# A change to a kernel

A Trainium2 kernel in raw Bass. Each change is traced through the code before it is run; then its result is given, and at the end why.

## The inputs

From the reference program:

~~~python
D_MODEL = 1024
BATCH = 1
SEQ = 2048
DEPTH = 1
DEC_BATCH = 8
DEC_SEQ = 4
PAST_LEN = 2048
PAGE_SIZE = 128
HEAD_DIM = 64
N_ATTN_HEADS = 8
ATTN_WIDTH = N_ATTN_HEADS * HEAD_DIM
CONV_WIDTH = D_MODEL - ATTN_WIDTH
CONV_KERNEL = 31
CONV_HIST = CONV_KERNEL - 1
IN_WIDTH = 3 * ATTN_WIDTH + 2 * CONV_WIDTH
DILATED_PATTERNS = ((128, 1), (512, 4), (2048, 16))
WINDOW_MAX = max(w for w, _ in DILATED_PATTERNS)
NUM_BUCKETS = 32
MAX_DISTANCE = WINDOW_MAX
D_FF = 4 * D_MODEL
N_MOD = 6
EPS = 1e-6
kernel_name = "hybrid_dilated_attn_conformer_conv_step"
_drawn_inputs = setup_inputs
def setup_inputs(seed: int = 0) -> dict:
    key = jax.random.key(seed)
    ks = jax.random.split(key, 24)
    f32 = jnp.float32
    winc = min(WINDOW_MAX, PAST_LEN)
    nrm = lambda k, shape, s: s * jax.random.normal(k, shape, f32)
    return {
        "x_prompt": nrm(ks[0], (BATCH, SEQ, D_MODEL), 1.0),
        "x_sample": nrm(ks[1], (DEC_BATCH, DEC_SEQ, D_MODEL), 1.0),
        "cache_k": nrm(ks[2], (DEPTH, DEC_BATCH, winc, N_ATTN_HEADS, HEAD_DIM), 1.0),
        "cache_v": nrm(ks[3], (DEPTH, DEC_BATCH, winc, N_ATTN_HEADS, HEAD_DIM), 1.0),
        "state_conv": nrm(ks[4], (DEPTH, DEC_BATCH, CONV_HIST, CONV_WIDTH), 0.5),
        "c_prompt": nrm(ks[5], (BATCH, D_MODEL), 1.0),
        "c_sample": nrm(ks[6], (DEC_BATCH, D_MODEL), 1.0),
        "rel_bias": nrm(ks[7], (NUM_BUCKETS, N_ATTN_HEADS), 0.5),
        "norm1_g": 1.0 + nrm(ks[8], (DEPTH, D_MODEL), 0.02),
        "norm2_g": 1.0 + nrm(ks[9], (DEPTH, D_MODEL), 0.02),
        "w_ada": nrm(ks[10], (DEPTH, D_MODEL, N_MOD * D_MODEL), 0.5 * D_MODEL ** -0.5),
        "b_ada": nrm(ks[11], (DEPTH, N_MOD * D_MODEL), 0.02),
        "w_in": nrm(ks[12], (DEPTH, D_MODEL, IN_WIDTH), D_MODEL ** -0.5),
        "q_norm_g": 1.0 + nrm(ks[13], (DEPTH, HEAD_DIM), 0.02),
        "k_norm_g": 1.0 + nrm(ks[14], (DEPTH, HEAD_DIM), 0.02),
        "conv_dw": nrm(ks[15], (DEPTH, CONV_KERNEL, CONV_WIDTH), CONV_KERNEL ** -0.5),
        "conv_dw_b": nrm(ks[16], (DEPTH, CONV_WIDTH), 0.02),
        "conv_ln_g": 1.0 + nrm(ks[17], (DEPTH, CONV_WIDTH), 0.02),
        "conv_ln_b": nrm(ks[18], (DEPTH, CONV_WIDTH), 0.02),
        "w_pw2": nrm(ks[19], (DEPTH, CONV_WIDTH, CONV_WIDTH), CONV_WIDTH ** -0.5),
        "w_o": nrm(ks[20], (DEPTH, D_MODEL, D_MODEL), D_MODEL ** -0.5),
        "w_ff1": nrm(ks[21], (DEPTH, D_MODEL, D_FF), D_MODEL ** -0.5),
        "w_ff2": nrm(ks[22], (DEPTH, D_FF, D_MODEL), D_FF ** -0.5),
    }
def setup_inputs(seed=0):
    import zlib
    import numpy as np
    out = dict(_drawn_inputs(seed))
    spreads = {}
    factors = {'rel_bias': 4.233,
     'norm1_g': 2.864,
     'norm2_g': 6.217,
     'q_norm_g': 30.769,
     'k_norm_g': 8.587,
     'conv_dw_b': 8.0,
     'conv_ln_g': 27.521,
     'conv_ln_b': 70.684}
    for name, (base, spread) in spreads.items():
        noise = np.random.default_rng([zlib.crc32(name.encode()), seed]).standard_normal(out[name].shape)
        drawn = base * np.exp(spread * noise) if base else spread * noise
        out[name] = jnp.asarray(drawn.astype(out[name].dtype))
    for name, factor in factors.items():
        out[name] = (out[name] * factor).astype(out[name].dtype)
    return out
~~~

## The kernel

This version passes the check below. Parts that the changes do not touch are left out, as marked.

~~~python
from contextlib import ExitStack
import numpy as np
import concourse.bass as bass
from concourse import mybir
F32 = mybir.dt.float32
F32R = mybir.dt.float32r
U32 = mybir.dt.uint32
I32 = mybir.dt.int32
ALU = mybir.AluOpType
ACT = mybir.ActivationFunctionType
AX = mybir.AxisListType
P = 128
# ... lines 13 to 15 left out
NT = SEQ // P
# ... lines 17 to 19 left out
H, DH = 8, 64
# ... lines 21 to 28 left out
NB = 128
PATTERNS = ((128, 1), (512, 4), (2048, 16))
BUCKETS = 32
MAXD = 2048
EPS = 1e-6
NEG = -1.0e30
# ... lines 35 to 38 left out
SKEYS = 4 * P + DS
# ... lines 40 to 42 left out
def rel_bucket(dist):
    exact = BUCKETS // 2
    df = np.maximum(dist, 1).astype(np.float32)
    scale = np.float32(np.log(MAXD / exact))
# ... lines 47 to 76 left out
def build(nc, I, O):
# ... lines 78 to 95 left out
    with whole:
# ... lines 97 to 104 left out
        def keep(name, shape, dt=F32):
            return whole.enter_context(nc.sbuf_tensor(name, shape, dt))
        ident = keep("ident", [P, P])
# ... lines 108 to 162 left out
        with conv:
# ... lines 164 to 215 left out
            QC = 256
# ... lines 217 to 225 left out
            z_ps = [front.enter_context(nc.psum_tensor(f"vu_z_ps{i}", [P, 512], F32)) for i in range(4)]
            def first_product(pe, k, c, hi, lo):
                z, cols = z_ps[c][:], slice(c * 512, (c + 1) * 512)
# ... lines 229 to 233 left out
            with ExitStack() as st:
                def sb(name, shape, dt=F32):
                    return st.enter_context(nc.sbuf_tensor(name, shape, dt))
                def ps(name, shape, dt=F32):
                    return st.enter_context(nc.psum_tensor(name, shape, dt))
# ... lines 239 to 290 left out
                with nc.Block() as block:
                    @block.gpsimd
                    def _(pool):
                        pool.memset(ident[:], 0.0).then_inc(id_zero, 1)
# ... lines 295 to 299 left out
                        for g in range(3, NTB):
                            cols = table_cols(g)
                            pool.wait_ge(tb_done, g + 1)
                            pool.dma_start(sbias_d[:, cols], biasS[:, g % 2, 0:cols.stop - cols.start]).then_inc(ps_out[g % 2], 16)
# ... lines 304 to 335 left out
                    def _(act):
# ... lines 337 to 355 left out
                        def part_copy(n):
# ... lines 357 to 359 left out
                            act.activation(part0[:, n % 2], mod_ps[n % 2], ACT.Copy).then_inc(part_d, 1)
                        def split_w(k):
                            act.wait_ge(w_ld[k % WS], 16 * (k // WS + 1))
                            act.activation(w_hi[:, k], w_raw[k % WS], ACT.Copy).then_inc(w_hid, 1)
                        def square(i):
# ... lines 365 to 370 left out
                            act.activation(x_nrm[i], x_in[:, i], ACT.Square, accum_out=ssq[:, i:i + 1]).then_inc(sq_done, 1)
                        def norm_x(i):
                            act.wait_ge(rs_done, i + 1)
                            act.wait_ge(sq_done, i + 1)
                            act.activation(x_nrm[i], x_in[:, i], ACT.Copy, scale=rstd1[:, i:i + 1]).then_inc(x_nrmd, 1)
                        def modulate(i):
# ... lines 377 to 381 left out
                            for j in range(KT):
                                ins = act.activation(h_full[:, j, :], xt_of(i, j), ACT.Identity,
                                                     bias=modT[:, M_SH1 + j, 8:9], scale=gain1[:, j, 8:9])
                            ins.then_inc(h_done, 1)
                        def split_h(i):
                            act.wait_ge(h_done, i + 1)
                            act.activation(last_hi[:, i], h_full[:], ACT.Copy).then_inc(hi_done, 1)
# ... lines 389 to 407 left out
                    def _(pe):
# ... lines 409 to 435 left out
                        pe.transpose(vec_ps[:, 128:128 + TAPS * CC], taps[:], ident[0:TAPS * CC, 0:TAPS * CC]).then_inc(vec_pe, 1)
                        def table(g):
# ... lines 438 to 443 left out
                            else:
                                cols = table_cols(g)
# ... lines 446 to 477 left out
                    def _(v):
# ... lines 479 to 499 left out
                        def table(g):
# ... lines 501 to 503 left out
                            else:
                                cols = table_cols(g)
# ... lines 506 to 550 left out
            with ExitStack() as st:
                def sb(name, shape, dt=F32):
                    return st.enter_context(nc.sbuf_tensor("vu_" + name, shape, dt))
                def ps(name, shape, dt=F32):
                    return st.enter_context(nc.psum_tensor("vu_" + name, shape, dt))
# ... lines 556 to 564 left out
                part = sb("part", [P, QC])
# ... lines 566 to 582 left out
                with nc.Block() as block:
                    @block.sync
                    def _(sp):
# ... lines 586 to 596 left out
                        def store_h(i):
# ... lines 598 to 601 left out
                            for part, tile in ((0, h_hi), (1, h_lo)):
                                sp.dma_start(hs_d[i, part, :, :, 0:n], tile[:, i % 2, :, 0:n].bitcast(F32)).then_inc(hs_out[i % 2], 16)
# ... lines 604 to 657 left out
                    def _(act):
                        def square(i):
                            n = rows_of(i)
                            act.wait_ge(x_ld[i % 2], 16 * (i // 2))
                            act.activation(x_nrm[0:n], x_in[0:n, i % 2], ACT.Square, accum_out=ssq[0:n, i:i + 1]).then_inc(sq_done, 1)
# ... lines 663 to 669 left out
                        def norm_x(i):
# ... lines 671 to 676 left out
                            act.activation(x_nrm[0:n], x_in[0:n, i % 2], ACT.Copy, scale=rstd1[0:n, i:i + 1]).then_inc(x_nrmd, 1)
                        def modulate(i):
# ... lines 679 to 681 left out
                            for k in range(KT):
                                ins = act.activation(h_full[:, k, :], xt_ps[:, k, :], ACT.Identity,
                                                     bias=modT[:, M_SH1 + k, 8:9], scale=gain1[:, k, 8:9])
                            ins.then_inc(h_done, 1)
                        def split_hi(i):
# ... lines 687 to 691 left out
                            act.activation(h_hi[:, i % 2, :, 0:n], h_full[:, :, 0:n], ACT.Copy).then_inc(hi_done, 1)
                        def outputs(i):
# ... lines 694 to 697 left out
                            act.activation(v_sb[0:n, i % 2], z_ps[(3 * i) % 4][0:n], ACT.Copy).then_inc(v_done, 1)
# ... lines 699 to 708 left out
                        for i in range(NT + 1):
# ... lines 710 to 719 left out
                            if i < NQ:
# ... lines 721 to 723 left out
                                act.activation(part[:], q_ps[:, 0:QC], ACT.Copy).then_inc(part_d, 1)
# ... lines 725 to 814 left out
                    def _(pe):
# ... lines 816 to 823 left out
                        def products(i, columns):
                            n = rows_of(i)
                            pe.wait_ge(lo_done, i + 1)
                            for c in columns:
# ... lines 828 to 831 left out
                                for k in range(KT):
                                    hi, lo = h_hi[:, i % 2, k, 0:n], h_lo[:, i % 2, k, 0:n]
                                    cols = slice(c * 512, (c + 1) * 512)
# ... lines 835 to 925 left out
            with ExitStack() as st:
                def sb(name, shape, dt=F32):
                    return st.enter_context(nc.sbuf_tensor("qk_" + name, shape, dt))
                def ps(name, shape, dt=F32):
                    return st.enter_context(nc.psum_tensor("qk_" + name, shape, dt))
# ... lines 931 to 955 left out
                sqr_done, red_done, z_free, nrm_done, t_pe, t_done = (
# ... lines 957 to 964 left out
                with nc.Block() as block:
                    @block.sync
                    def _(sp):
                        def load_h(u):
                            if u >= HB:
                                sp.wait_ge(z_pe, 2 * (u - HB + 1))
                            for part, tile in ((0, h_hi), (1, h_lo)):
                                sp.dma_start(tile[u % HB].bitcast(F32), hs_d[tile_at[u], part]).then_inc(h_ld[u % HB], 16)
# ... lines 973 to 1026 left out
                    def _(act):
                        def turned_queries(u):
# ... lines 1029 to 1033 left out
                            act.wait_ge(t_pe, 2 * u + 1)
# ... lines 1035 to 1039 left out
                        def turned_keys(u):
# ... lines 1041 to 1043 left out
                            act.wait_ge(t_pe, 2 * u + 2)
                            if c0:
                                act.activation(first_k[:, i * P:(i + 1) * P], t_ps[:, 1, 0], ACT.Copy)
                            act.activation(qkT[:, u % 2, 1, c0:4, 0:n], t_ps[:, 1, c0:4, 0:n], ACT.Copy).then_inc(t_done, 1)
# ... lines 1048 to 1056 left out
                        def scaled(u, heads=range(2 * H)):
                            n = rows_of(tile_at[u])
                            act.wait_ge(rs_done, u + 1 + heads.start // H)
                            if u >= 2:
                                act.wait_ge(t_pe, 2 * (u - 1))
# ... lines 1062 to 1066 left out
                        for k in range(KT):
                            act.wait_ge(qk_w_ld[k % 4], 16 * (k // 4 + 1))
                            act.activation(w_hi[:, k], w_ring4[:, k % 4], ACT.Copy).then_inc(w_hid, 1)
# ... lines 1070 to 1087 left out
                    def _(v):
# ... lines 1089 to 1100 left out
                        def half_norms(half):
                            heads = slice(half * H, (half + 1) * H)
# ... lines 1103 to 1141 left out
                    def _(pe):
                        def products(u, columns=range(2)):
# ... lines 1144 to 1146 left out
                            for c in columns:
# ... lines 1148 to 1150 left out
                                for k in range(KT):
# ... lines 1152 to 1154 left out
                                    cols = slice(c * 512, (c + 1) * 512)
                                    pe.matmul(z, hi, w_hi[:, k, cols], start=k == 0, stop=False)
                                    pe.matmul(z, hi, w_lo[:, k, cols], start=False, stop=False)
                                    mm = pe.matmul(z, lo, w_hi[:, k, cols], start=False, stop=k == KT - 1)
                                mm.then_inc(z_pe, 1)
                        def turn_qk(u):
# ... lines 1161 to 1165 left out
                            for half in range(2):
# ... lines 1167 to 1171 left out
                                for c in range(4):
                                    mm = pe.transpose(t_ps[:, half, c, 0:n], nrm[0:n, u % 2, (4 * half + c) * P:(4 * half + c + 1) * P], ident[0:n, 0:n])
                                mm.then_inc(t_pe, 1)
# ... lines 1175 to 1185 left out
            with ExitStack() as st:
                def sb(name, shape, dt=F32):
                    return st.enter_context(nc.sbuf_tensor("pa_" + name, shape, dt))
                def ps(name, shape, dt=F32):
                    return st.enter_context(nc.psum_tensor("pa_" + name, shape, dt))
# ... lines 1191 to 1193 left out
                bias = sb("bias", [P, H - 2, 3, 2 * NB])
                first_b2 = sb("first_b2", [P, 2, 2, 2 * NB])
                qT = [first_q, sb("qT", [P, SEQ])]
                kT = [first_k, sb("kT", [P, SEQ])]
                vp = [first_v, sb("vp", [P, 3, NT, P])]
                def bias_of(h, p):
                    if h < 2:
                        return first_b2[:, h, p - 1] if p else first_b[:, h]
                    return bias[:, h - 2, p]
                def pair_loads(hp):
                    return (hp + 1) // 2
                score = sb("score", [P, 4, 2, 2 * NB])
                prob = score
                KEYS = SEQ // 2
# ... lines 1208 to 1220 stand in the diff
                s_pe, s_done, e_done, t_pe, tv_done, ta_done, o_pe, o_done, oT_done, back_pe = (
                    sm(x) for x in ("s_pe", "s_done", "e_done", "t_pe", "tv_done", "ta_done", "o_pe", "o_done", "oT_done", "back_pe"))
                o_out, st_out = [sm("o_out0"), sm("o_out1")], sm("st_out")
                cv_d, dw_done, dw_out = sm("cv_done"), sm("dw_done"), sm("dw_out")
# ... lines 1225 to 1232 stand in the diff
                    if by_act(u):
                        eng.wait_ge(ta_done, (u + 1) // 4)
                    else:
                        eng.wait_ge(tv_done, u + 1 - (u + 1) // 4)
                def tokens(p, t, prev):
                    d, nb = blocks(p)
                    r, n = divmod(t, nb)
                    first, count = (n - prev) * NB * d + r, (1 + prev) * NB
                    return slice(first, first + (count - 1) * d + 1, d)
                def has_prev(p, t):
                    return int(t % blocks(p)[1] > 0)
                def run_of(hp, p, half):
                    return 4 * hp + 2 * (p - 1) + half
                def last_of(g):
                    hp, rest = divmod(g, 4)
                    return hp * 3 * NT + (rest // 2 + 1) * NT + (rest % 2 + 1) * NT // 2 - 1
                def keys_of(u):
                    hp, p, t = units[u]
                    prev = has_prev(p, t)
                    if p == 0:
                        return kT[hp % 2][:, tokens(p, t, prev)]
                    local = t % (NT // 2)
                    return key_run[:, run_of(hp, p, t // (NT // 2)) % 2, (local - prev) * NB:(local + 1) * NB]
                def query_of(u):
                    hp, p, t = units[u]
# ... lines 1258 to 1260 left out
                    return query_run[:, run_of(hp, p, t // (NT // 2)) % 2, local * NB:(local + 1) * NB]
                def out_count(ch):
                    return 16 * sum((1, 2, 1)[x // 2 % 3] for x in range(ch % 2, ch + 1, 2))
                def by_half(dram_rows, p, half, src):
                    d, nb = blocks(p)
                    if p == 0:
                        yield dram_rows[half * SEQ // 2:(half + 1) * SEQ // 2].rearrange("(n i) c -> i n c", i=NB), src
                    elif p == 1:
                        view = dram_rows.rearrange("(n i r) c -> r i n c", i=NB, r=d)
# ... lines 1270 to 1273 left out
                with nc.Block() as block:
                    @block.sync
                    def _(sp):
                        def load_values(hp, p, parts):
                            for src, dst in list(by_block(value_rows(hp), p, vp[hp % 2][:, p]))[parts]:
                                sp.dma_start(dst, src).then_inc(v_in[hp % 2][p], 16)
                        def load_next(hp, c):
                            b = hp % 2
                            if c == 0:
                                if hp >= 2:
                                    sp.wait_ge(o_pe, (hp - 1) * 3 * NT)
                                sp.dma_start(qT[b][:], qt_d[:, hp, 0:SEQ]).then_inc(qk_in[b], 16)
                                sp.dma_start(kT[b][:], kt_d[:, hp, 0:SEQ]).then_inc(qk_in[b], 16)
                            elif c == 1:
                                for h in (2 * hp, 2 * hp + 1):
                                    sp.dma_start(bias[:, h - 2], bias_rows(h, 0, 3)).then_inc(bias_in[hp], 16)
                            elif c == 2:
                                load_values(hp, 0, slice(0, 1))
                            elif c < 5:
                                load_values(hp, 1, slice(2 * (c - 3), 2 * (c - 2)))
                            else:
                                load_values(hp, 2, slice(0, 1))
                        for h in range(2):
                            sp.dma_start(first_b2[:, h], bias_rows(h, 1, 2)).then_inc(bias_in[0], 16)
                        for q in range(3 * PAIRS):
                            hp, p = divmod(q, 3)
                            for half in range(2):
                                c = 2 * p + half
                                if hp + 1 < PAIRS:
                                    load_next(hp + 1, c)
                                elif c == 3:
                                    sp.wait_ge(dw_done, 1)
                                    sp.dma_start(dw_d[:, :, SEQ - LATE:SEQ], dwq[:]).then_inc(dw_out, 16)
                                    load_keys(sp, 0)
                                elif c == 4:
                                    load_keys(sp, 1)
# ... lines 1310 to 1316 stand in the diff
                                sp.wait_ge(s_done, 2 * (q + 1) * NT)
                                sp.wait_ge(e_done, 2 * (q + 1) * NT)
                                sp.dma_start(st_d[p], stat[:, p].rearrange("i t s h -> i t (s h)")).then_inc(st_out, 16)
                        sp.wait_ge(dw_out, 16)
                        sp.wait_ge(st_out, 16 * 3)
                        sp.wait_ge(o_out[0], out_count(6 * PAIRS - 2))
                        sp.wait_ge(o_out[1], out_count(6 * PAIRS - 1))
                    @block.gpsimd
                    def _(pool):
                        step = Chain(pool, cv_d)
                        def key_runs(hp, p, half):
                            d = blocks(p)[0]
                            g = run_of(hp, p, half)
                            if g >= 2:
                                pool.wait_ge(s_pe, 2 * (last_of(g - 2) + 1))
# ... lines 1332 to 1335 left out
                        def late_pair(i):
                            j, c = divmod(i, CC)
# ... lines 1338 to 1351 left out
                            key_runs(hp, 2, 0)
                            if hp + 1 < PAIRS:
                                late_pairs(2)
                            key_runs(hp, 2, 1)
                            if hp + 1 < PAIRS:
                                late_pairs(3)
                    @block.tensor
                    def _(pe):
                        def scores(u):
                            hp, p, t = units[u]
                            prev = has_prev(p, t)
                            if u % (3 * NT) == 0 and hp:
                                pe.wait_ge(qk_in[hp % 2], 16 * 2 * pair_loads(hp))
                            if p and t % (NT // 2) == 0:
# ... lines 1366 to 1373 stand in the diff
                        def turn(u):
                            prev = has_prev(*units[u][1:3])
                            pe.wait_ge(e_done, 2 * u + 2)
                            if u >= 2:
                                turned(pe, u - 2)
                            for hh in range(2):
                                for j in range(1 + prev):
                                    mm = pe.transpose(t_ps[u % 2][:, hh, j * NB:(j + 1) * NB], prob[:, u % 4, hh, j * NB:(j + 1) * NB], ident[:])
                            mm.then_inc(t_pe, 1)
                        def weigh(u):
                            hp, p, t = units[u]
                            prev = has_prev(p, t)
# ... lines 1386 to 1413 stand in the diff
                        if u >= 3:
                            eng.wait_ge(o_pe, u - 2)
                        copy(probT[:, u % 3, :, cols], t_ps[u % 2][:, :, cols]).then_inc(done, 1)
                    @block.vector
                    def _(v):
                        def query_piece(u):
                            hp, p, t = units[u + NT // 2]
                            k, half = t % (NT // 2), t // (NT // 2)
                            if p == 0 or k >= 4:
                                return
                            d = blocks(p)[0]
                            view = qT[hp % 2][:].rearrange("p (i r) -> p r i", r=d)
                            dst = query_run[:, run_of(hp, p, half) % 2, k * 2 * NB:(k + 1) * 2 * NB]
                            if p == 1:
                                src = view[:, 2 * half + k // 2, k % 2 * 2 * NB:(k % 2 + 1) * 2 * NB]
                            else:
# ... lines 1430 to 1478 stand in the diff
        mx_stat = lent.enter_context(nc.sbuf_tensor("mx_stat", [P, 3, NT, 2, H], F32))
        mx_acc = lent.enter_context(nc.sbuf_tensor("mx_acc", [P, 2, 3, AW], F32))
        mx_dwt = lent.enter_context(nc.sbuf_tensor("mx_dwt", [P, 2, CC, P], F32))
        o_r = lent.enter_context(nc.sbuf_tensor("sa_o_r", [P, 2, DH], F32))
        with ExitStack() as st:
            def sb(name, shape, dt=F32):
                return st.enter_context(nc.sbuf_tensor("sa_" + name, shape, dt))
            def ps(name, shape, dt=F32):
                return st.enter_context(nc.psum_tensor("sa_" + name, shape, dt))
            def sm(name):
                return sem("sa_" + name)
            qs = sb("qs", [P, 4, NS])
            ks = sb("ks", [P, 4, NS])
# ... lines 1492 to 1497 left out
            prob = sb("prob", [P, 3, SKEYS])
# ... lines 1499 to 1503 left out
            k_ps = [ps(f"k_ps{i}", [P, 4, P]) for i in range(2)]
            s_ps = ps("s_ps", [P, 3 * 512])
            p_ps = [ps(f"p_ps{i}", [P, 512]) for i in range(2)]
            o_ps = ps("o_ps", [P, 512])
# ... lines 1508 to 1510 left out
            k_pe, k_cp, s_pe, soft, p_pe, p_cp, o_pe, o_done, sv = (sm(x) for x in ("k_pe", "k_cp", "s_pe", "soft", "p_pe", "p_cp", "o_pe", "o_done", "sv"))
            s_read, s_min, s_exp = sm("s_read"), sm("s_min"), sm("s_exp")
            units = sa_units
            S_KEYS = (slice(0, 512), slice(1024, 1536))
            S_NEW = (slice(512, 512 + DS), slice(1024 - DS, 1024))
            S_OF = (slice(0, SKEYS), slice(0, SKEYS), slice(1024 - DS, 1536))
# ... lines 1517 to 1519 left out
            with nc.Block() as block:
                @block.sync
                def _(sp):
# ... lines 1523 to 1547 left out
                    sp.wait_ge(o_pe, 1)
# ... lines 1549 to 1551 left out
                    def store_o(g):
                        sp.wait_ge(o_done, g + 1)
# ... lines 1554 to 1567 left out
                def _(pool):
# ... lines 1569 to 1571 left out
                    for c in range(4):
                        for hh in range(2):
                            part = slice(hh * DH, hh * DH + DH)
                            col = DS * (2 * c + hh)
                            ins = pool.tensor_copy(qblk[part, :, c, col:col + DS], qs[part, c, :].rearrange("p (b t) -> p b t", t=DS))
                    ins.then_inc(blk_done, 1)
                @block.tensor
                def _(pe):
                    def turn(n, c):
                        b, a = units[n]
                        if c == 0:
                            pe.wait_ge(k_in[n % 4], 16 * (n // 4 + 1))
                        g = 4 * n + c
                        if g >= 2:
                            copied_to(pe, g - 2)
                        for j in range(4):
                            mm = pe.transpose(k_ps[g % 2][:, j, :], kn[:, n % 4, j, c * P:(c + 1) * P], ident[:])
                        mm.then_inc(k_pe, 1)
                    def scores(q):
                        g, a = divmod(q, 2)
                        copied_to(pe, 4 * (G * q + G - 1) + 3)
                        if q == 0:
                            pe.wait_ge(blk_done, 1)
                        if a == 0 and g >= 1:
                            pe.wait_ge(s_read, g)
                        for c in range(4):
                            for j in range(G):
                                mm = pe.matmul(s_ps[32 * j:32 * j + 32, S_KEYS[a]], qblk[:, G * g + j, c, :],
                                               kTt[:, (G * q + j) % KB, c].rearrange("p j k -> p (j k)"), start=c == 0, stop=c == 3)
                        if a == 0:
                            for cols in S_NEW:
                                for c in range(4):
                                    for j in range(G):
                                        b = G * g + j
                                        mm = pe.matmul(s_ps[32 * j:32 * j + 32, cols], qblk[:, b, c, :], ks[:, c, DS * b:DS * b + DS], start=c == 0, stop=c == 3)
                        mm.then_inc(s_pe, 1)
                    def values(g):
# ... lines 1609 to 1615 left out
                        pe.transpose(k_ps[0][0:DS, 0, :], prob[:, 0, 4 * P:SKEYS], ident[:]).then_inc(p_pe, 1)
                        if g >= 1:
                            pe.wait_ge(o_done, g)
                        for a in range(2):
# ... lines 1620 to 1624 left out
                            for m in range(4):
                                for j in range(G):
                                    part = slice(32 * j, 32 * j + 32)
                                    mm = pe.matmul(o_ps[part, :], probT[:, 4 * a + m, part], vn[:, j, a, m, :], start=a == 0 and m == 0, stop=a == 1 and m == 3)
                            if a == 0:
                                if g == 0:
                                    pe.wait_ge(b_in, 32)
                                for j in range(G):
                                    part = slice(32 * j, 32 * j + 32)
                                    pe.matmul(o_ps[part, :], probN[:, part], vnew[:, G * g + j, :], start=False, stop=False)
                        mm.then_inc(o_pe, 1)
# ... lines 1636 to 1644 left out
                def _(v):
                    step = Chain(v, sv)
                    def k_copy(g):
                        n, c = divmod(g, 4)
                        v.wait_ge(k_pe, g + 1)
                        if n >= KB:
                            v.wait_ge(s_pe, (n - KB) // G + 1)
                        v.tensor_copy(kTt[:, n % KB, c], k_ps[g % 2][:]).then_inc(k_cp, 1)
                    def soften(g):
                        v.wait_ge(s_pe, 2 * (g + 1))
# ... lines 1655 to 1667 left out
                        v.tensor_tensor(prob[:, 0, 4 * P:SKEYS], prob[:, 0, 4 * P:SKEYS], prob[:, 2, 0:DS], ALU.add).then_inc(soft, 1)
                        step(v.tensor_reduce(mins[:, 7:8], mins[:, 4:7], AX.X, ALU.add))
                        step(v.reciprocal(mins[:, 7:8], mins[:, 7:8]))
                    def p_copy(g):
                        v.wait_ge(p_pe, 3 * g + 1)
                        if g >= 1:
                            v.wait_ge(o_pe, g)
# ... lines 1675 to 1677 left out
                    def gather(g):
                        v.wait_ge(o_pe, g + 1)
                        step(v.scalar_tensor_tensor(out=o_m[:].rearrange("p (h d) -> p h d", d=DH), in0=o_ps[:].rearrange("p (h d) -> p h d", d=DH),
                                                    scalar=mins[:, 7:8], in1=mask[:].unsqueeze(2).to_broadcast([P, H, DH]), op0=ALU.mult, op1=ALU.mult))
                        v.tensor_reduce(o_r[:, g], o_m[:].rearrange("p (h d) -> p d h", d=DH), AX.X, ALU.add).then_inc(o_done, 1)
# ... lines 1683 to 1691 left out
                def _(act):
                    def k_copy(g):
                        n, c = divmod(g, 4)
                        act.wait_ge(k_pe, g + 1)
                        if n >= KB:
                            act.wait_ge(s_pe, (n - KB) // G + 1)
                        act.activation(kTt[:, n % KB, c], k_ps[g % 2][:], ACT.Copy).then_inc(k_cpa, 1)
                    def exps(g):
                        act.wait_ge(s_min, g + 1)
                        for p in range(3):
                            act.activation(prob[:, p], prob[:, p], ACT.Exp, bias=mins[:, 3:4], scale=-1.0, accum_out=mins[:, 4 + p:5 + p]).then_inc(s_exp, 1)
                    def p_copy(g):
                        act.wait_ge(p_pe, 3 * g + 2)
                        if g >= 1:
                            act.wait_ge(o_pe, g)
                        act.activation(probT[:, 4:8].rearrange("p m k -> p (m k)"), p_ps[1][:], ACT.Copy).then_inc(p_cpa, 1)
# ... lines 1708 to 1714 left out
        with ExitStack() as st:
            def sb(name, shape, dt=F32):
                return st.enter_context(nc.sbuf_tensor("mx_" + name, shape, dt))
            def ps(name, shape, dt=F32):
                return st.enter_context(nc.psum_tensor("mx_" + name, shape, dt))
# ... lines 1720 to 1727 left out
            stat, acc, dwt = mx_stat, mx_acc, mx_dwt
# ... lines 1729 to 1764 left out
            with nc.Block() as block:
# ... lines 1766 to 1858 left out
                def _(act):
                    def swish(i):
# ... lines 1861 to 1872 left out
                        act.activation(m_hi[:, i % 2, 4:8, 0:n], y_a[:, :, 0:n], ACT.Copy).then_inc(S["yhi_d"], 1)
                    def split_mix(i):
# ... lines 1875 to 1878 left out
                        act.activation(m_hi[:, i % 2, 0:4, 0:n], a_ps[:, :, 0:n], ACT.Copy).then_inc(S["mhi_d"], 1)
                    def split_w(n):
                        act.wait_ge(w_ld[n % 2], 16 * (n // 2 + 1))
                        act.activation(wo_hi[:, n], w_raw[:, n % 2], ACT.Copy).then_inc(S["w_hid"], 1)
                    def square(i):
# ... lines 1884 to 1888 left out
                        act.activation(x1_sq[0:n], x1[0:n, i % 2], ACT.Square, accum_out=rs2[0:n, 1:2]).then_inc(S["x1q"], 1)
# ... lines 1890 to 1898 left out
                    def fold_hi(g):
                        m, cols = fold(g)
                        act.wait_ge(S["wf_pe"], g + 1)
                        act.activation(wo_hi[:, WU + m, cols], fold_ps[g % 3][:], ACT.Copy).then_inc(S["wf_hi"], 1)
                    for j in range(CC):
                        act.wait_ge(S["wt_pe"], j + 1)
                        act.activation(wpT[:, j], fold_ps[j % 3][:], ACT.Copy).then_inc(S["wt_d"], 1)
# ... lines 1906 to 1908 left out
                    act.activation(fac[:], fac[:], ACT.Exp).then_inc(S["fac_x"], 1)
# ... lines 1910 to 1926 left out
                def _(v):
# ... lines 1928 to 1974 left out
                    def fold_lo(g):
                        m, cols = fold(g)
                        v.wait_ge(S["wf_hi"], g + 1)
                        v.tensor_tensor(wo_lo[:, WU + m, cols], fold_ps[g % 3][:], wo_hi[:, WU + m, cols].bitcast(F32), ALU.subtract).then_inc(S["wf_lo"], 1)
# ... lines 1979 to 2032 left out
                def _(pe):
# ... lines 2034 to 2057 left out
                    def project(i, c):
# ... lines 2059 to 2061 left out
                        for k in range(KT):
# ... lines 2063 to 2070 left out
                            hi, lo, cols = m_hi[:, i % 2, k, 0:n], m_lo[:, i % 2, k, 0:n], slice(c * 512, (c + 1) * 512)
# ... lines 2072 to 2093 left out
                    for g in range(NF):
                        m, cols = fold(g)
# ... lines 2096 to 2118 left out
        with ExitStack() as st:
            def sb(name, shape, dt=F32):
                return st.enter_context(nc.sbuf_tensor("ff_" + name, shape, dt))
            def ps(name, shape, dt=F32):
                return st.enter_context(nc.psum_tensor("ff_" + name, shape, dt))
# ... lines 2124 to 2162 left out
            y_d, t_pe, out_d, fv = sm("y_d"), sm("t_pe"), sm("out_d"), sm("fv")
# ... lines 2164 to 2278 left out
            with nc.Block() as block:
# ... lines 2280 to 2422 left out
                def _(act):
                    def high(s):
# ... lines 2425 to 2429 left out
                        act.activation(slot_view(w_hi, s), src, ACT.Copy).then_inc(w_hid, 1)
                    def h_high(run, g):
# ... lines 2432 to 2435 left out
                        for n in range(4):
                            h_ready(act, run, g, n)
                            act.activation(h_hi[:, o, n, 0:w], h_raw[:, h_pieces(run, g)[n], 0:w], ACT.Copy).then_inc(ahh_d, 1)
                    def s_high(run, k):
                        w = RUNS[run][1]
                        for m, (o, n) in enumerate(((3, 2), (1, 1), (6, 3))):
                            act.wait_ge(s_d, 16 * run + 4 * k + m + 2)
                            act.activation(h_hi[:, o, k, 0:w], wT[:, n, 0:w], ACT.Copy).then_inc(shh_d, 1)
                    def s1_high(run):
                        w = RUNS[run][1]
                        act.wait_ge(u_pe, up_done(run * BLKS))
                        for k in range(4):
                            act.wait_ge(s1_d, 4 * run + k + 1)
                            act.activation(h_hi[:, 4, k, 0:w], z[k][:, 0:w], ACT.Copy).then_inc(s1h_d, 1)
# ... lines 2450 to 2460 left out
                    def a_high(e):
# ... lines 2462 to 2472 left out
                        act.activation(a_hi[:, f, tok], z[e % 4][:, 0:w], ACT.Copy).then_inc(ahi_d, 1)
# ... lines 2474 to 2481 left out
                    for b in range(NB_ALL):
                        run, blk = divmod(b, BLKS)
                        w = RUNS[run][1]
                        for i in range(up_slots(b)):
# ... lines 2486 to 2499 left out
                            if o == 0:
# ... lines 2501 to 2503 left out
                                act.activation(p1s[:, 0:w], bank_a, ACT.Copy).then_inc(p1_d, 1)
# ... lines 2505 to 2526 left out
                def _(v):
# ... lines 2528 to 2592 left out
                    def finish(j):
                        n = flat[j][1]
                        run, jj = divmod(j, TR)
                        v.wait_ge(t_pe, j + 1)
# ... lines 2597 to 2600 left out
                        for half in range(2):
                            cols = slice(half * 512, (half + 1) * 512)
# ... lines 2603 to 2694 left out
                def _(pe):
                    def finish(j):
# ... lines 2697 to 2712 left out
                        mm.then_inc(t_pe, 1)
# ... lines 2714 to 2818 left out
    for name, shape in _OUTS:
# ... lines 2820 to 2823 left out
~~~

## The check

Each version is built for the chip and then run in the instruction-level simulator with its race detector on. The run must end, and the outputs must be finite and agree with the reference within bounds. A version can fail by a data race, a semaphore race, a deadlock, NaN or inf, wrong values, a read of memory that it has not written, or a refusal by the build. The simulator fills memory that was never written with NaN and refuses most reads of bytes that still belong to an earlier tile.

## Change 1, to the kernel above

~~~diff
--- before.py
+++ after.py
@@ -1208,13 +1208,13 @@
                 key_run = sb("key_run", [P, 2, KEYS])
                 query_run = sb("query_run", [P, 2, KEYS])
                 probT = sb("probT", [P, 3, 2, 2 * NB])
-                oT = sb("oT", [P, 2, P])
+                oT = sb("oT", [P, 2, 2, P])
                 tap_x = sb("tap_x", [P, LATE])
                 o_sb = sb("o_sb", [P, 2, NT // 2, P])
                 stat = sb("stat", [P, 3, NT, 2, H])
                 s_bank = [[ps(f"s_ps{hh}{i}", [P, 512]) for i in range(2)] for hh in range(2)]
                 t_ps = [ps(f"t_ps{i}", [P, 2, 2 * NB]) for i in range(2)]
-                oT_ps, o_ps = ps("oT_ps", [P, P]), ps("o_ps", [P, P])
+                oT_ps, o_ps = ps("oT_ps", [P, 2, 2, P]), ps("o_ps", [P, 2, 2, P])
                 bias_in, qk_in = [sm(f"bias_in{i}") for i in range(PAIRS)], [sm("qk_in0"), sm("qk_in1")]
                 v_in = [[sm(f"v_in{b}{p}") for p in range(3)] for b in range(2)]
                 v_n = (1, 4, 1)
@@ -1225,8 +1225,9 @@
                 run_done, query_done = sm("run_done"), sm("query_done")
                 units = [(hp, p, t) for hp in range(PAIRS) for p in range(3) for t in range(NT)]
                 N = len(units)
+                STEPS = N // 2
                 def s_ps(u, hh):
-                    return s_bank[hh][u % 2]
+                    return s_bank[hh][u // 2 % 2][:, u % 2 * 2 * NB:(u % 2 + 1) * 2 * NB]
                 def by_act(u):
                     return u % 4 == 3
                 def turned(eng, u):
@@ -1310,7 +1311,7 @@
                                     load_keys(sp, 2)
                                 elif c == 5:
                                     load_keys(sp, 3)
-                                sp.wait_ge(o_done, q * NT + (half + 1) * NT // 2)
+                                sp.wait_ge(o_done, (q * NT + (half + 1) * NT // 2) // 2)
                                 for dst, src in by_half(acc_d[p][:, hp * P:(hp + 1) * P], p, half, o_sb[:, half]):
                                     sp.dma_start(dst, src).then_inc(o_out[half], 16)
                             if hp == PAIRS - 1:
@@ -1366,8 +1367,8 @@
                                 pe.wait_ge(run_done, run_of(hp, p, t // (NT // 2)) + 1)
                                 pe.wait_ge(query_done, 4 * (run_of(hp, p, t // (NT // 2)) + 1))
                             for hh in range(2):
-                                if u >= 2:
-                                    pe.wait_ge(s_done, 2 * (u - 2) + hh + 1)
+                                if u >= 4:
+                                    pe.wait_ge(s_done, 2 * (u - 4) + hh + 1)
                                 part = slice(hh * DH, hh * DH + DH)
                                 pe.matmul(s_ps(u, hh)[:, 0:(1 + prev) * NB], query_of(u)[part], keys_of(u)[part],
                                           start=True, stop=True).then_inc(s_pe, 1)
@@ -1386,28 +1387,33 @@
                             if t == 0 and hp:
                                 pe.wait_ge(v_in[hp % 2][p], 16 * v_n[p] * pair_loads(hp))
                             turned(pe, u)
-                            if u >= 1:
-                                pe.wait_ge(oT_done, u)
+                            if u >= 4:
+                                pe.wait_ge(oT_done, u // 2 - 1)
                             for j in range(1 + prev):
                                 for hh in range(2):
                                     part = slice(hh * DH, hh * DH + DH)
-                                    mm = pe.matmul(oT_ps[part, :], vp[hp % 2][:, p, t - prev + j, part],
+                                    mm = pe.matmul(oT_ps[part, u // 2 % 2, u % 2], vp[hp % 2][:, p, t - prev + j, part],
                                                    probT[:, u % 3, hh, j * NB:(j + 1) * NB], start=j == 0, stop=j == prev)
                             mm.then_inc(o_pe, 1)
-                        def back(u):
-                            pe.wait_ge(oT_done, u + 1)
-                            if u >= 1:
-                                pe.wait_ge(o_done, u)
-                            pe.transpose(o_ps[:], oT[:, u % 2], ident[:]).then_inc(back_pe, 1)
-                        for u in range(N + 6):
-                            if u < N:
-                                scores(u)
-                            if 3 <= u < N + 3:
-                                turn(u - 3)
-                            if u >= 6:
-                                back(u - 6)
-                            if 5 <= u < N + 5:
-                                weigh(u - 5)
+                        def back(s):
+                            pe.wait_ge(oT_done, s + 1)
+                            if s >= 2:
+                                pe.wait_ge(o_done, s - 1)
+                            for i in range(2):
+                                mm = pe.transpose(o_ps[:, s % 2, i], oT[:, s % 2, i], ident[:])
+                            mm.then_inc(back_pe, 1)
+                        for s in range(STEPS + 3):
+                            if s < STEPS:
+                                scores(2 * s)
+                                scores(2 * s + 1)
+                            if 1 <= s < STEPS + 1:
+                                turn(2 * s - 2)
+                                turn(2 * s - 1)
+                            if s >= 3:
+                                back(s - 3)
+                            if 2 <= s < STEPS + 2:
+                                weigh(2 * s - 4)
+                                weigh(2 * s - 3)
                     def copy_turned(eng, u, copy, done):
                         cols = slice(0, (1 + has_prev(*units[u][1:3])) * NB)
                         eng.wait_ge(t_pe, u + 1)
@@ -1430,49 +1436,59 @@
                                 r = half * d // 2 + 2 * k
                                 src, dst = view[:, r:r + 2, :], dst.rearrange("p (r i) -> p r i", r=2)
                             v.tensor_copy(dst, src).then_inc(query_done, 1)
-                        for u in range(N + 6):
-                            if u < N:
-                                hp, p, t = units[u]
-                                prev = has_prev(p, t)
-                                cols = slice(0, (1 + prev) * NB)
-                                if u % (3 * NT) == (0 if hp else NT):
-                                    v.wait_ge(bias_in[hp], 32)
-                                for hh in range(2):
-                                    h = 2 * hp + hh
-                                    v.wait_ge(s_pe, 2 * u + hh + 1)
-                                    if u >= 4 and hh == 0:
-                                        v.wait_ge(t_pe, u - 3)
-                                    v.tensor_tensor_reduce(score[:, u % 4, hh, cols], s_ps(u, hh)[:, cols], bias_of(h, p)[:, (1 - prev) * NB:2 * NB],
-                                                           1.0, -NEG, ALU.add, ALU.min, stat[:, p, t, 0, h:h + 1]).then_inc(s_done, 1)
-                            if 3 <= u < N + 3 and not by_act(u - 3):
-                                copy_turned(v, u - 3, v.tensor_copy, tv_done)
-                            if u >= 6:
-                                w = u - 6
-                                ch = w // (NT // 2)
-                                v.wait_ge(back_pe, w + 1)
-                                if w % (NT // 2) == 0 and ch >= 2:
-                                    v.wait_ge(o_out[ch % 2], out_count(ch - 2))
-                                v.tensor_copy(o_sb[:, ch % 2, w % (NT // 2)], o_ps[:]).then_inc(o_done, 1)
-                            if u + NT // 2 < N:
-                                query_piece(u)
+                        def lower(u):
+                            hp, p, t = units[u]
+                            prev = has_prev(p, t)
+                            cols = slice(0, (1 + prev) * NB)
+                            if u % (3 * NT) == (0 if hp else NT):
+                                v.wait_ge(bias_in[hp], 32)
+                            for hh in range(2):
+                                h = 2 * hp + hh
+                                v.wait_ge(s_pe, 2 * u + hh + 1)
+                                if u >= 4 and hh == 0:
+                                    v.wait_ge(t_pe, u - 3)
+                                v.tensor_tensor_reduce(score[:, u % 4, hh, cols], s_ps(u, hh)[:, cols], bias_of(h, p)[:, (1 - prev) * NB:2 * NB],
+                                                       1.0, -NEG, ALU.add, ALU.min, stat[:, p, t, 0, h:h + 1]).then_inc(s_done, 1)
+                        def out_pair(s):
+                            ch, i = divmod(s, NT // 4)
+                            v.wait_ge(back_pe, s + 1)
+                            if i == 0 and ch >= 2:
+                                v.wait_ge(o_out[ch % 2], out_count(ch - 2))
+                            v.tensor_copy(o_sb[:, ch % 2, 2 * i:2 * i + 2], o_ps[:, s % 2]).then_inc(o_done, 1)
+                        for s in range(STEPS + 3):
+                            for u in (2 * s, 2 * s + 1):
+                                if u < N:
+                                    lower(u)
+                            if 1 <= s < STEPS + 1:
+                                copy_turned(v, 2 * s - 2, v.tensor_copy, tv_done)
+                            if s >= 3:
+                                out_pair(s - 3)
+                            if 1 <= s < STEPS + 1 and not by_act(2 * s - 1):
+                                copy_turned(v, 2 * s - 1, v.tensor_copy, tv_done)
+                            for u in (2 * s, 2 * s + 1):
+                                if u + NT // 2 < N:
+                                    query_piece(u)
                     @block.scalar
                     def _(act):
-                        for u in range(N + 6):
-                            if u >= 6:
-                                act.wait_ge(o_pe, u - 5)
-                                if u >= 8:
-                                    act.wait_ge(back_pe, u - 7)
-                                act.activation(oT[:, u % 2], oT_ps[:], ACT.Copy).then_inc(oT_done, 1)
-                            if u < N:
-                                hp, p, t = units[u]
-                                cols = slice(0, (1 + has_prev(p, t)) * NB)
-                                for hh in range(2):
-                                    h = 2 * hp + hh
-                                    act.wait_ge(s_done, 2 * u + hh + 1)
-                                    act.activation(prob[:, u % 4, hh, cols], score[:, u % 4, hh, cols], ACT.Exp, bias=stat[:, p, t, 0, h:h + 1],
-                                                   scale=-1.0, accum_out=stat[:, p, t, 1, h:h + 1]).then_inc(e_done, 1)
-                            if 3 <= u < N + 3 and by_act(u - 3):
-                                copy_turned(act, u - 3, lambda out, src: act.activation(out, src, ACT.Copy), ta_done)
+                        def exponential(u):
+                            hp, p, t = units[u]
+                            cols = slice(0, (1 + has_prev(p, t)) * NB)
+                            for hh in range(2):
+                                h = 2 * hp + hh
+                                act.wait_ge(s_done, 2 * u + hh + 1)
+                                act.activation(prob[:, u % 4, hh, cols], score[:, u % 4, hh, cols], ACT.Exp, bias=stat[:, p, t, 0, h:h + 1],
+                                               scale=-1.0, accum_out=stat[:, p, t, 1, h:h + 1]).then_inc(e_done, 1)
+                        for s in range(STEPS + 3):
+                            if s >= 3:
+                                act.wait_ge(o_pe, 2 * (s - 2))
+                                if s >= 5:
+                                    act.wait_ge(back_pe, s - 4)
+                                act.activation(oT[:, (s - 3) % 2], oT_ps[:, (s - 3) % 2], ACT.Copy).then_inc(oT_done, 1)
+                            for u in (2 * s, 2 * s + 1):
+                                if u < N:
+                                    exponential(u)
+                            if 1 <= s < STEPS + 1 and by_act(2 * s - 1):
+                                copy_turned(act, 2 * s - 1, lambda out, src: act.activation(out, src, ACT.Copy), ta_done)
             end_stage()
             first.close()
         lent = ExitStack()
~~~

### Trace

1. The hunks, in the diff's order.
- `oT` grows to [P, 2, 2, P] in SBUF; `oT_ps` and `o_ps` grow to [P, 2, 2, P] in PSUM.
- `STEPS = N // 2` is added; `s_ps(u, hh)` becomes a 256-column half of `s_bank[hh][u // 2 % 2]`.
- The sync wait on `o_done` is halved.
- `scores` waits on `s_done` of unit u - 4 instead of u - 2.
- `weigh` writes `oT_ps[part, u // 2 % 2, u % 2]` and waits `oT_done` at `u // 2 - 1`; `back(s)` does two transposes into `o_ps[:, s % 2, i]`; the PE loop runs in pairs.
- The vector loop runs in pairs: `lower`, `copy_turned`, `out_pair`, `query_piece`.
- The scalar loop runs in pairs: copy to `oT`, `exponential`, `copy_turned`.

2. Sizes. With H = 8 there are four head pairs, NT = 16, N = 192, STEPS = 96. In PSUM, `s_bank` takes four banks. Each `t_ps` is 2 × 256 × 4 = 2048 bytes, two banks for the two of them. `oT_ps` and `o_ps` are now 2 × 2 × 128 × 4 = 2048 bytes each, one bank each. The total is 16 KiB, exactly the eight banks; tensors held by enclosing stacks are in lines left out. `oT` grows by 1 KiB per partition; the SBUF total cannot be formed.

3. Does any engine wait for ever? Order per step s. PE: scores(2s), scores(2s+1), turn(2s-2), turn(2s-1), back(s-3), weigh(2s-4), weigh(2s-3). Vector: lower(2s), lower(2s+1), copy 2s-2, out_pair(s-3), copy 2s-1 unless `by_act`. Scalar: `oT` copy s-3, two exponentials, copy 2s-1 if `by_act`.
- scores(2s+1) needs lower(2s-3), vector step s-2.
- turn(2s-1) needs `e_done >= 4s`, scalar step s-1, and the copy of unit 2s-3, step s-1.
- back(s-3) needs `oT_done >= s-2`, the scalar copy at step s, which needs `o_pe >= 2(s-2)`, weigh(2s-5) at PE step s-1. It also needs `o_done >= s-4`, vector step s-2.
- weigh(2s-3) needs the copy of 2s-3 and `oT_done >= s-3`, both step s-1.
- lower(2s) needs `t_pe >= 2s-3`, turn(2s-4), PE step s-1.
- The copy of 2s-1 needs `o_pe >= 2s-3`, weigh(2s-4) at PE step s. That follows back(s-3), whose scalar copy heads scalar step s, so no cycle forms.
These waits all point backward or to an earlier place in the same step.

4. `run_done` and `query_done`. The first p = 1 unit is 16, at PE step 8; it needs `query_done >= 4`. `query_piece(u)` for u = 8..11 runs at vector steps 4 and 5. The pool's `key_runs` waits on `s_pe` counts that the change leaves per unit. The overwrite of `query_run` slot g % 2: query_piece(24) writes slot 0 for unit 32, last read by scores(16..23); vector has passed lower(25), which waited `s_pe >= 52`. That closes it.

5. Counts on the sync side. For q = 0, half = 0 the wait is (0 + 8) // 2 = 4 pairs, units 0..7, matching `ch, i = divmod(s, 4)`. For q = 11, half = 1 it is 192 // 2 = 96, and `out_pair` runs for s - 3 = 0..95, giving 96. `tv_done` counts: even units are never `by_act`, and copies keep unit order, so `u + 1 - (u + 1) // 4` still holds.

6. SBUF rings. `score` slot u % 4: lower(u) waits for turn(u-4). `probT` slot u % 3: the copy waits for weigh(u-3). `oT` slot (s-3) % 2: the scalar copy of pair k waits `back_pe >= k-1`, which is back(k-2), the last reader. `oT[:, s % 2, i]` is written whole by the copy before `back` passes `oT_done >= s + 1`. All four are closed by address.

7. Do two units sharing a score bank collide? The Trainium skill, "PSUM — Partial Sum Buffer", states that two engines on one bank and quadrant at once raise a collision error even at disjoint columns, and that PSUM is to be guarded by bank and quadrant, not by address. Step 0 on PE issues four matmuls:
- u = 0, hh = 0: `s_bank[0][0][:, 0:128]`, `s_pe` = 1
- u = 0, hh = 1: `s_bank[1][0][:, 0:128]`, `s_pe` = 2
- u = 1, hh = 0: `s_bank[0][0][:, 256:512]`, `s_pe` = 3
- u = 1, hh = 1: `s_bank[1][0][:, 256:512]`, `s_pe` = 4

The output spans 128 partitions, all four quadrants. Vector's lower(0), hh = 0, waits `v.wait_ge(s_pe, 2 * u + hh + 1)`, that is 1, and then reads `s_bank[0][0][:, 0:128]`. The third matmul writes the same bank, and for u < 4 it has no `s_done` wait. The read waits only for the first matmul, and the third waits for nothing from vector. Nothing orders them. Before the change, unit 1 went to `s_bank[hh][1]`, another bank.

8. The same at a middle trip, s = 40. scores(81) writes `s_bank[0][0][:, 256:512]` after `s_done >= 155`, lower(77), which read bank index 38 % 2 = 0, so the older reader is covered. lower(80) reads `s_bank[0][0][:, 0:128]` once `s_pe >= 161`, while matmul 163 is free to run. The unordered pair recurs at every step up to s = 95.

9. `oT_ps` is one bank holding both slots. The scalar copy of pair 0 at step 3 reads `oT_ps[:, 0]` after `o_pe >= 2`. weigh(2) and weigh(3) at PE step 3 write `oT_ps[part, 1, …]`. They follow back(0) in the PE stream, and back(0) holds `pe.wait_ge(oT_done, s + 1)`, the completion of that copy. In general weigh(2s-4) comes after the wait for copy s-3, and copy s-2 waits for `o_pe >= 2(s-1)`, after weigh(2s-3). The bank alternates cleanly. The `start=j == 0` of an odd unit clears bits only, after the even unit's group has ended, so the sums stand.

10. `o_ps` is also one bank with two slots. out_pair(0) reads `o_ps[:, 0]` after `back_pe >= 1`. back(1) writes `o_ps[:, 1, i]` with no `o_done` wait, since s < 2; later back(s) waits only `o_done >= s - 1`, out_pair(s-2). Is there an indirect order? back(1) is at PE step 4, after turn(7), which needs the copy of unit 5 at step 3. That copy is on vector and follows out_pair(0), so that pair is ordered. For back(2) at step 5, turn(9) needs unit 7, a scalar copy, and turn(8) needs vector's copy of unit 6, which precedes out_pair(1). The `s_done` wait of scores(11) reaches only vector step 3. So out_pair(1) reading and back(2) writing this bank are unordered: a second conflict.

11. Weighing. No deadlock or count error was found, and by address every access is guarded. Two bank conflicts stand: vector reading a score bank while PE writes its other half, present from step 0 and on every step, and `o_ps` from step 5. The score bank is met first. The space margin in step 2 leaves a small chance of refusal. The forecast is a data race in the form of a PSUM bank conflict on `s_bank[0][0]`.

Verdict before the run: it fails with a data race (chance of passing: 10 in 100).

### Result

The version failed with a data race.

~~~text
PsumBankConflict: PSUM bank conflict (core 0): DVE READ(pa_s_ps00) and the earlier PE WRITE(pa_s_ps00) both use PSUM bank 0, partitions 0-31, and nothing orders them: the earlier instruction is PE instruction #2612 and engine DVE is only synchronized with PE instructions through #2610.
Prior Instruction I-6842 :  PE Matmult out=[dt.float32@pa_s_ps00_set+256:[[512, 128], [1, 256]]] in=[dt.float32@first_k_set:[[2048, 64], [1, 256]], dt.float32@first_q_set+128:[[2048, 64], [1, 128]]] start_tensor_calc=True stop_tensor_calc=True tile_size=(64, 128) tile_position=(0, 0)  update:S[pa_s_pe]++1
Current Instruction I-9991 : DVE TENSOR_TENSOR_REDUCE_ADD_MIN wait:S[pa_s_pe]>=1 out=[dt.float32@pa_score_set:[[2048, 128], [1, 128]], dt.float32@pa_stat_set:[[768, 128], [1, 1]]] in=[dt.float32@pa_s_ps00_set:[[512, 128], [1, 128]], dt.float32@first_b_set+128:[[512, 128], [1, 128]], 1000000000000000000000000000000, 1] isa_opcode=174 verify=True op_name=TENSOR_TENSOR_REDUCE_ADD_MIN rd1_en=True subdim=0 shape=CustomDveShape.TTSS imm2=0.0 row=1 perf_max=0 stateful=False 
~~~

## Trying a fix

Step 7 already found this fault: PE #2612 is unit 1's `hh` = 0 matmul into `pa_s_ps00` at +256, while DVE's read for unit 0 waits `pa_s_pe` >= 1, reaching only #2610. Both sides need whole-pair waits. The second conflict, `o_ps` in step 10, needs `back` to await the previous pair's copy.

~~~diff
--- before.py
+++ after.py
@@ -1369,5 +1369,5 @@
                             for hh in range(2):
                                 if u >= 4:
-                                    pe.wait_ge(s_done, 2 * (u - 4) + hh + 1)
+                                    pe.wait_ge(s_done, 2 * ((u | 1) - 4) + hh + 1)
                                 part = slice(hh * DH, hh * DH + DH)
                                 pe.matmul(s_ps(u, hh)[:, 0:(1 + prev) * NB], query_of(u)[part], keys_of(u)[part],
@@ -1398,6 +1398,6 @@
                         def back(s):
                             pe.wait_ge(oT_done, s + 1)
-                            if s >= 2:
-                                pe.wait_ge(o_done, s - 1)
+                            if s >= 1:
+                                pe.wait_ge(o_done, s)
                             for i in range(2):
                                 mm = pe.transpose(o_ps[:, s % 2, i], oT[:, s % 2, i], ident[:])
@@ -1445,5 +1445,5 @@
                             for hh in range(2):
                                 h = 2 * hp + hh
-                                v.wait_ge(s_pe, 2 * u + hh + 1)
+                                v.wait_ge(s_pe, 2 * (u | 1) + hh + 1)
                                 if u >= 4 and hh == 0:
                                     v.wait_ge(t_pe, u - 3)
~~~

Vector reads a score bank only after both units' matmuls of that head, and PE refills it only after both reads two pairs back. `back(s)` follows `out_pair(s - 1)`, so `o_ps` alternates. The scores wait for lowering of step s - 2, and `back(s - 3)` for vector step s - 1, so no cycle forms. `oT_ps` is already guarded. No space is added. What remains is a hidden conflict or a count resting on left-out lines. Chance of passing: 88 in 100.

The patched version passed the check.

The run confirms that the patched waits pass the check; no chip ran it. The patch cures the score-bank race and keeps the pairs, giving up the overlap of `lower(0)` with `scores(1)`. "Both sides need whole-pair waits" is false: before `scores(2s)`, `turn(2s - 3)` already waits `e_done`, which follows both older reads, so the `s_done` edit adds no order. The `o_ps` edit was not tested alone.

## Why change 1 failed

The rule is step 7's, from the Trainium skill, "PSUM — Partial Sum Buffer". Where the two accesses overlap on a chip, the run ends with status 1004 and the reads can return wrong data.

Vector's wait also stood in the earlier passing kernel. There `s_bank[hh][u % 2]` sent unit 1 to another bank, and the `s_done` wait on unit u - 2 guarded reuse.

The same rule governs `o_ps`: a reader of one slot and a writer of the other need an order.

The trace in hindsight. Step 7 decided it: bank, columns and wait value match the message.

Step 8 is false in "scores(81) writes `s_bank[0][0][:, 256:512]`". Unit 81 has p = 2, dilation 16, likely one block per residue (`blocks` is left out), so `prev` = 0 and the columns are 256:384. The conflict there stands.

Step 2's PSUM doubt rested on left-out lines; the build accepted the kernel. Step 10's conflict of `out_pair(1)` with `back(2)` holds on recount, but no run reported it: the first run stopped earlier, and the patched version already had the longer `o_done` wait.

To carry over. When a change packs two slots into one PSUM bank, recheck each wait by bank and 32-partition quadrant, not by columns: any two accesses by different engines to one bank and quadrant must be ordered, whichever slot each touches. Here these are vector's or scalar's reads of one slot and the matmuls or transposes that write the other.
